# A change to a kernel

A Trainium2 kernel in Tile. Each change is traced through the code before it is run; then its result is given, and at the end why.

## The inputs

From the reference program:

~~~python
D_MODEL = 1024
BATCH = 1
SEQ = 512
DEPTH = 2
N_A_LAYERS = DEPTH // 2
N_B_LAYERS = DEPTH - N_A_LAYERS
MEM_LEN = 256
MEM_HEADS = 4
MEM_HEAD_DIM = 64
MEM_W = MEM_HEADS * MEM_HEAD_DIM
MIX_W = D_MODEL
MAIN_W = MIX_W - MEM_W
GLA_HEADS = 4
GLA_DV = MAIN_W // GLA_HEADS
GLA_DK = GLA_DV // 2
GLA_RANK = 16
GLA_GATE_NORM = 16.0
GLA_CHUNK = 16
NSA_HEADS = 12
NSA_GROUPS = 4
NSA_HEAD_DIM = MAIN_W // NSA_HEADS
NSA_REP = NSA_HEADS // NSA_GROUPS
CMP_BLOCK = 32
CMP_STRIDE = 16
CMP_HIDDEN = 128
SEL_BLOCK = 64
SEL_TOPK = 16
WINDOW = 512
Q_BLOCK = 64
REL_BUCKETS = 32
REL_MAX_DIST = 128
FFN_DIM = 2816
CONV_WIDTH = 3
EPS = 1e-6
GLA_SIZES = (GLA_HEADS * GLA_DK, GLA_HEADS * GLA_DK, GLA_HEADS * GLA_DV, GLA_HEADS * GLA_DV, GLA_RANK, MEM_W)
GLA_IN = sum(GLA_SIZES)
NSA_SIZES = (NSA_HEADS * NSA_HEAD_DIM, NSA_HEADS * 3, MEM_W)
NSA_IN = sum(NSA_SIZES)
SHARED_KV_W = 6 * NSA_GROUPS * NSA_HEAD_DIM
kernel_name = 'hybrid_gla_nsa_yoco_trunk'
~~~

The reference program's inputs, by name, type and shape:

~~~text
x: float32 [1, 512, 1024]
mem: float32 [1, 256, 1024]
norm_mix: float32 [2, 1024]
norm_mem: float32 [2, 1024]
w_mem_kv: float32 [2, 1024, 512]
w_out: float32 [2, 1024, 1024]
norm_ffn: float32 [2, 1024]
w_up: float32 [2, 1024, 5632]
conv_w: float32 [2, 3, 5632]
conv_b: float32 [2, 5632]
w_down: float32 [2, 2816, 1024]
gla_w_in: float32 [1, 1024, 2576]
gla_w_gate_up: float32 [1, 16, 384]
gla_b_gate: float32 [1, 384]
gla_out_norm: float32 [1, 192]
nsa_w_in: float32 [1, 1024, 1060]
kv_norm: float32 [1024]
w_kv_shared: float32 [1024, 1536]
cmp_pos: float32 [2, 32, 64]
cmp_w1: float32 [2, 2048, 128]
cmp_b1: float32 [2, 128]
cmp_w2: float32 [2, 128, 64]
cmp_b2: float32 [2, 64]
rel_bias: float32 [32, 12]
final_norm: float32 [1024]
~~~

## The kernel

This version passes the check below. Parts that the changes do not touch are left out, as marked.

~~~python
import math
from contextlib import ExitStack
import numpy as np
import concourse.bacc as bacc
import concourse.bass as bass
import concourse.tile as tile
from concourse import mybir
from concourse.bass_utils import run_bass_kernel_spmd
from concourse.masks import make_identity
F32 = mybir.dt.float32
FR = mybir.dt.float32r
AF = mybir.ActivationFunctionType
# ... lines 13 to 89 left out
    for l, slots in enumerate(((3, 1, 0, 2), (0, 1, 3, 2))):
# ... lines 91 to 110 left out
def shape_constants():
# ... lines 112 to 137 left out
    low = mask[:, :6].copy()
# ... lines 139 to 161 left out
class Ordered:
    def __init__(self, trunk, engine):
        self.trunk, self.engine, self.on, self.last = trunk, engine, False, None
    def __getattr__(self, name):
        f = getattr(self.engine, name)
        def call(*a, **kw):
            ins = f(*a, **kw)
            if self.last is not None:
                self.trunk.after(ins, self.last)
# ... lines 171 to 174 left out
class Trunk:
    def __init__(self, nc, tc, ctx, I, out, W):
        self.nc, self.tc, self.I, self.out, self.W = nc, tc, I, out, W
# ... lines 178 to 180 left out
        self.xp = P("xp", 8)
        self.wraw = P("wraw", 4)
# ... lines 183 to 202 left out
    def t(self, pool, shape, tag, dt=F32, bufs=None):
        self.n += 1
        kw = {} if bufs is None else {"bufs": bufs}
# ... lines 206 to 208 left out
    def setup(self):
        nc, I = self.nc, self.I
# ... lines 211 to 217 left out
        for a, b, c in ((-136, S, (0, 256)), (S, 2 * S, (256, 512)), (2 * S, 3 * S, None), (3 * S, 4 * S, (512, 1024)),
                        (4 * S, 5 * S, None), (5 * S, 6 * S, None), (6 * S, 8 * S, None)):
            nc.sync.dma_start(rows[:, n + a:n + b], I["xp"][:, 136 + a:136 + b])
            if c is not None:
                nc.sync.dma_start(raw[:, c[0]:c[1]], I["wp"][self.W["glak"][0]][:, c[0]:c[1]])
# ... lines 223 to 233 left out
    def copy(self, prev, n=1):
        for b, half in self.copies[:n]:
            ins = self.nc.sync.dma_start(self.quarter(self.qsum, b, 2 * half, 2), self.quarter(self.I["qd"], b, 2 * half, 2))
            self.after(ins, prev)
        del self.copies[:n]
    def pace(self, prev, n=1):
        src, dst, q = self.I["qd"], self.qsum, self.quarter
        for b, stage in self.jobs[:n]:
# ... lines 242 to 244 left out
            self.tc.add_manual_dep(ins.ins, prev.ins.name, mybir.DependencyInfo(mybir.DependencyClass.Sync, mybir.DependencyReason.DATA), reason="order")
# ... lines 246 to 262 left out
    def after(self, ins, prev):
        self.tc.add_manual_dep(ins.ins, prev.ins.name, mybir.DependencyInfo(mybir.DependencyClass.NoSync, mybir.DependencyReason.DATA),
                               reason="order")
# ... lines 266 to 273 left out
    def wget(self, i, gain=None, ks=range(KC), halves=False):
        nc = self.nc
        raw = self.wload(i)
        if gain is not None and len(ks) <= 4:
# ... lines 278 to 280 left out
            for r, k in enumerate(ks):
                o = slice(n * r, n * r + n)
                self.split_to(wh[:, o], wl[:, o], raw[:, o], self.gain(gain, k))
                if i == self.W["nsav"][3] and self.mem_scale:
                    self.after(self.high_ins, self.mem_scale)
            return wh, wl
        if gain is not None:
# ... lines 288 to 300 left out
        self.split_ins = nc.scalar.activation(wh, raw, AF.Copy)
# ... lines 302 to 308 left out
    def split_to(self, hi, lo, src, scale=None):
        act, dve = self.act, self.dve
        if scale is None:
            self.high_ins = act.activation(hi, src, AF.Copy)
            self.low_half = dve.tensor_tensor(out=lo, in0=src, in1=hi.bitcast(F32), op=ALU.subtract)
        else:
            self.high_ins = act.activation(hi, src, AF.Copy, scale=scale)
            dve.scalar_tensor_tensor(out=lo, in0=src, scalar=scale, in1=hi.bitcast(F32), op0=ALU.mult, op1=ALU.subtract)
    def split_x(self, gain, ks=range(KC)):
        for k in ks:
            self.x[k] = self.split(self.h[k], self.xp, [128, S], "x", scale=None if gain is None else self.gain(gain, k))
    def projA(self, ps, w, M=128, N=S, x=None, late=False, at=(), ks=range(KC)):
# ... lines 321 to 323 left out
        if late:
            steps.sort(key=lambda t: t[1] is wl)
        at = dict(at)
# ... lines 327 to 333 left out
    def stepsB(self, name, first, rows, N, banks, x, gain=None, ready=()):
        nc = self.nc
        for c in range(KC // rows):
            ks = range(rows * c, rows * c + rows)
            wh, wl = ready[c] if ready else self.wget(self.W[name][first + c], gain, ks)
            for r, k in enumerate(ks):
                xh, xl = x[k]
                a, b = wh[:, N * r:N * r + N], wl[:, N * r:N * r + N]
                for t, ps in enumerate(banks):
# ... lines 343 to 364 left out
    def rms_rows(self, N, tag):
# ... lines 366 to 369 left out
        self.nc.scalar.copy(self.rb, pb[:, :N])
# ... lines 371 to 393 left out
    def split_q(self, out, behind):
        for qd, hi, lo in out:
            self.split_to(hi, lo, qd)
            self.after(self.high_ins, behind)
# ... lines 398 to 411 left out
    def project_q(self, w, rb, pool, bufs=1, bank="acc"):
        ps = self.ps(bank)
        self.projA(ps, w)
        if bank == "sc":
            self.copy(self.move)
# ... lines 417 to 431 left out
    def mem_kv(self, l, keep, rows=None, late=None, ahead=None, behind=()):
        nc, I = self.nc, self.I
        mK = []
        with ExitStack() as own:
            if rows is None:
# ... lines 437 to 444 left out
            for m in range(2):
                w = self.wget(self.W[f"memk{l}"][m])
                if rows and m:
                    for c in range(2):
                        wv.append(self.wget(self.W[f"memv{l}"][c]))
                        for ins, prev in zip((self.split_ins, self.low_ins), behind):
                            self.after(ins, prev)
                self.projA(pk[m], w, N=MEM, x=mx, at=at[m])
                if l == 0:
                    self.copy(self.move)
# ... lines 455 to 471 left out
    def mem_att(self, qfs, pool, dup, mK, mV, mo, first, fill, act=False, close=None):
# ... lines 473 to 495 left out
        def turn(m, qt):
# ... lines 497 to 499 left out
            for hh in range(2):
# ... lines 501 to 503 left out
                eng = nc.vector.tensor_copy if hh else nc.scalar.copy
# ... lines 505 to 543 left out
    def gla_layer(self):
        nc, I, tc = self.nc, self.I, self.tc
        with ExitStack() as outer:
# ... lines 547 to 557 left out
            def keep(ins):
                if not fixed:
                    return
                if laid:
                    self.after(ins, laid[0])
# ... lines 563 to 569 left out
            with tc.tile_pool(name="glap", bufs=1) as pp:
# ... lines 571 to 579 left out
                early = [(wh, wl), self.wget(self.W["glaq"][0])]
                second = self.split_ins
                early.append(self.wget(self.W["glak"][1]))
                third = self.split_ins
# ... lines 584 to 586 left out
                def pe(ins):
                    if last:
                        self.after(ins, last[0])
# ... lines 590 to 604 left out
                for k in range(KC):
                    ins = self.sq_step(k, self.h[k], S)
                    self.after(ins, second if k < 4 else third)
                def queries_keys(i):
# ... lines 609 to 611 left out
                    else:
                        qp = self.ps("sc" if i == 3 else "acc")
                        self.projA(qp, self.wget(self.W[("glak", "glaq")[r]][j]))
                        if i > 3:
                            self.copy(self.move, 2)
# ... lines 617 to 633 left out
                self.after(nc.vector.tensor_scalar_mul(gnh, self.vec[:, V_GON:V_GON + 6], 0.5), ins)
# ... lines 635 to 649 left out
                with tc.tile_pool(name="memk0", bufs=1, side="right") as mk:
                    mK, mV = self.mem_kv(0, mk)
                    self.early_exp()
                    with tc.tile_pool(name="mema0", bufs=1, side="right") as mp:
                        qfs = [self.project_q(self.wget(self.W["glamq"][m]), rb, mp, bufs=2, bank="sc") for m in range(2)]
# ... lines 655 to 661 left out
                        def values():
                            for g, (rows, N) in enumerate(((2, 512), (4, 256))):
                                pv = [self.ps("acc" if t < 2 else "po") for t in range(4)]
                                for n, _ in enumerate(self.stepsB("glav", 4 * g, rows, N, pv, self.x)):
                                    if g == 0 and n % 8 == 4:
                                        decays(n // 8)
                                    if n % 8 == 0:
                                        self.copy(self.move)
# ... lines 670 to 681 left out
            with tc.tile_pool(name="glac", bufs=2) as cp:
# ... lines 683 to 690 left out
                def gates():
                    for f in range(6):
                        wh, wl = self.wget(self.W["glag"][f])
# ... lines 694 to 713 left out
                def parts(f, dst):
                    if main[f] is None:
                        main[f] = (self.t(self.xp, [128, S], "xh", FR), self.t(self.xp, [128, S], "xl", FR))
                    self.split_to(main[f][0][:, dst], main[f][1][:, dst], sgT[f][:, dst])
# ... lines 718 to 738 left out
                def front(c, h, E):
# ... lines 740 to 754 left out
                    nc.scalar.copy(C[:64, :64], C[:64, 64:])
                    nc.scalar.copy(C[:64, 64:], pa[:64, 448:])
# ... lines 757 to 765 left out
                def turned(h, E, po):
                    tr(po[:, 384:384 + DK], E[:, 8, h % 2, :], self.ident[:DK, :DK])
                    kT = self.t(cp, [128, DK], "kT")
                    nc.scalar.copy(kT, po[:, 384:384 + DK])
# ... lines 770 to 778 left out
                def results(c, h, po, ss):
                    vv = v[:, c, DV * h:DV * h + DV]
                    nc.scalar.copy(vv, po[:, :DV])
# ... lines 782 to 790 left out
                ws, banks = {}, {}
                L, R = slice(0, 256), slice(256, 512)
                def rows(m, k, cs, first=False, last=False):
                    o = slice(128 * k, 128 * k + 128)
                    (wh, wl), (xh, xl) = ws[m], main[k]
                    for i, (a, b) in enumerate(((wh, xh), (wl, xh), (wh, xl))):
                        mm(banks[m][:, cs], a[:, o], b[:, cs], start=first and i == 0, stop=last and i == 2)
                        yield
                def leads():
                    for m in range(3):
                        ws[m] = self.wget(self.W["out0"][m])
                        banks[m] = self.ps("acc" if m < 2 else "sc")
# ... lines 803 to 823 left out
                for P in range(8):
# ... lines 825 to 837 left out
                    self.copy(laid[0])
                    for n in range(13 if P < 6 else 9 if nxt else 8):
                        if n in some:
                            turn(*some[n], "sc")
                        if nxt and n == max(some, default=0):
                            tots[nxt] = products(nxt // 2, nxt % 2, Es[nxt])
                            if P:
                                ins = norm((P - 1) // 2, (P - 1) % 2, sums[(P - 1) // 2])
                                self.after(ins, done[0])
                        fill(1)
                    if not nxt:
                        self.after(norm(3, 0, sums[3]), merged[0])
# ... lines 850 to 865 left out
                    else:
                        finish()
                        turn(5, (0, 1))
                        for f in range(6):
                            parts(f, L)
                        fill(6)
                for f in range(3):
                    ins = turn(f, (2, 3))
                    parts(f, R)
                fill(24)
                self.after(norm(3, 1, sums[3]), ins)
                for f in range(3, 6):
                    turn(f, (2, 3))
                    parts(f, R)
# ... lines 880 to 885 left out
                for m in range(3):
# ... lines 887 to 889 left out
                    self.residual(m, banks[m], 4)
            self.w_out(0, main, 3, 0)
    def w_out(self, l, main, first=0, lead=3, marks=()):
        nc = self.nc
        def part(m, ks):
            wh, wl = ws[m]
            for k in ks:
                o = slice(128 * k, 128 * k + 128)
                for i, (a, b) in enumerate(((wh, main[k][0]), (wl, main[k][0]), (wh, main[k][1]))):
                    self.move = nc.tensor.matmul(banks[m], a[:, o], b, start=k == 6 and i == 0, stop=k == 5 and i == 2)
        ws, banks = {}, {}
        for m in range(lead):
            ws[m] = self.wget(self.W[f"out{l}"][m])
            for ins, prev in zip((self.split_ins, self.low_ins), marks[m] if marks else ()):
                self.after(ins, prev)
            banks[m] = self.ps("acc" if m < 2 else "sc")
            part(m, (6, 7))
        for m in range(first, 8):
            if m >= lead:
                ws[m] = self.wget(self.W[f"out{l}"][m])
                for ins, prev in zip((self.split_ins, self.low_ins), marks[m] if m < len(marks) else ()):
                    self.after(ins, prev)
                banks[m] = self.ps("acc")
# ... lines 913 to 916 left out
            self.copy(self.move)
            self.residual(m, banks[m], 4 + l)
    def conv(self, l, j, half, u, dst, parts=("act", "dve")):
# ... lines 920 to 922 left out
        if "act" in parts:
            self.conv_ins = self.act.activation(dst, u, AF.Identity, scale=tap(2), bias=tap(3))
        if "dve" in parts:
            for i in (1, 2):
                self.dve.scalar_tensor_tensor(out=dst[:, i:], in0=u[:, :S - i], scalar=tap(2 - i), in1=dst[:, i:], op0=ALU.mult, op1=ALU.add)
    def up(self, l, pool, rows, us, fill, gate, pe, ahead, space=None, seven=None):
# ... lines 929 to 931 left out
        if fast:
            E, O, T, V, W4 = slice(0, 256), slice(256, 512), {}, [], []
# ... lines 934 to 938 left out
        def forms(n):
# ... lines 940 to 961 left out
            else:
# ... lines 963 to 965 left out
                V[:] = [self.t(space, [128, 2, 256], "sums")]
        def pairs(js):
            act, dve = self.act, self.dve
            ops, mms = seven
            wp, up, qd, qs, q = self.I["wp"], self.W[f"up{l}"], self.I["qd"], self.qsum, self.quarter
# ... lines 971 to 979 left out
            def load():
                if not items:
                    return
                parts = items.pop(0)
                if parts[0] in (0, 1, 2):
                    raws.append((parts[0], ahead[0](parts[0])))
                    return
                n, c = sum(src.shape[-1] for src in parts), 0
# ... lines 988 to 992 left out
                for src in parts:
# ... lines 994 to 1017 left out
            def step(j, half, u, dst, *parts):
                self.conv(l, j, half, u, dst, parts)
                if "act" in parts:
                    if l or j < js[-1]:
                        self.pace(self.conv_ins, int(l or half or j % 2))
                    if l == 0 and j % 2 and j < js[-1]:
                        self.copy(self.conv_ins)
# ... lines 1025 to 1038 left out
            for j in js:
# ... lines 1040 to 1051 left out
                v2, = V
# ... lines 1053 to 1072 left out
                act.copy(v, A)
# ... lines 1074 to 1108 left out
        def back():
# ... lines 1110 to 1115 left out
            def some(prev):
                if turns:
                    ins = nc.gpsimd.dma_start(*turns.pop(0))
                    self.tc.add_manual_dep(ins.ins, prev.ins.name, mybir.DependencyInfo(mybir.DependencyClass.Sync, mybir.DependencyReason.DATA), reason="order")
            return some
        for j in range(NJ):
# ... lines 1122 to 1134 left out
            w = [ready.pop(0) if ready else self.wget(self.W[f"up{l}"][2 * j])]
            pu[0] = self.ps("acc")
            if j == RAW:
                w.append(self.wget(self.W[f"up{l}"][2 * j + 1]))
# ... lines 1139 to 1143 left out
                for k in range(KC):
                    if l == 0 and k == 5:
                        ready.append(self.wget(self.W[f"up{l}"][2 * j + 2]))
                        nc.vector.tensor_tensor(out=us[0], in0=pu[0], in1=self.rb, op=ALU.mult)
                    self.x[k] = self.split(rows[k], self.xp, [128, S], "x", scale=None if fast else self.gain(4 + l, k))
            else:
                mm(0, range(KC))
                fill(j, 0)
                w.append(ready.pop(0) if ready else self.wget(self.W[f"up{l}"][2 * j + 1]))
# ... lines 1153 to 1168 left out
            self.copy(self.conv_ins)
# ... lines 1170 to 1178 left out
    def ffn_features(self, l):
        nc, tc, T = self.nc, self.tc, NJ // 2
        E, O = slice(0, 256), slice(256, 512)
# ... lines 1182 to 1184 left out
        banks, ops, last = {}, {}, []
# ... lines 1186 to 1202 left out
        def parts(s, w=None):
            if s in made:
                return
            made.add(s)
            q, k, n = steps[s]
            w = raw(s) if w is None else w
            wh, wl = (self.t(self.wsp, [128, 1024], t, FR).rearrange("p (k c) -> p k c", k=2)[:, :n] for t in ("wh", "wl"))
            self.split_to(wh, wl, w)
            if q in (1, 2):
                b = [t[:, k:k + n] for t in (B11 if q == 1 else B21)]
            else:
                b = self.t(ap, [128, 4, S], "rows", FR, bufs=2)
                b = [b[:, 2 * i].rearrange("p (k t) -> p k t", k=2)[:, :n] for i in range(2)]
                self.split_to(*b, (B22 if q == 3 else T4)[:, k:k + n])
            ops[s] = wh, wl, *b
        def step(s, fs=range(4)):
            q, k, n = steps[s]
            wh, wl, h, lo = ops[s]
            for kk in range(n):
                product(banks[q], wh[:, kk], wl[:, kk], h[:, kk], lo[:, kk], q == 1 and k + kk == 0, k + kk == T - 1, fs)
        with ExitStack() as stack:
# ... lines 1224 to 1267 left out
            def mms(p, qs):
                if not banks:
                    banks.update({5: two("sc"), 7: two("po"), 6: two("pt")})
                for q in qs:
                    product(banks[q], *ops[p][q], *toks[p][q], p == 0, p == T - 1)
# ... lines 1273 to 1287 left out
            back = self.up(l, pool, rows, [us[:, half] for half in range(2)], fill, gate, pe, (raw, parts), ap, (ops, mms))
            N, Q = len(steps), (T + 1) // 2
            x = [None] * KC
            def square(m, c):
                if m == 4:
                    self.sqacc = self.t(self.tmp, [128, S], "sqacc", bufs=1)
                    nc.scalar.activation(self.sqacc, self.h[m], AF.Square)
                    return
                sq = self.t(self.tmp, [128, S], "sq", bufs=2)
                nc.scalar.activation(sq[:, c], self.h[m][:, c], AF.Square)
                add(self.sqacc[:, c], self.sqacc[:, c], sq[:, c])
            def row(m, c):
                if x[m] is None:
                    x[m] = [self.t(self.xp, [128, S], "x" + t, FR) for t in "hl"]
                self.split_to(x[m][0][:, c], x[m][1][:, c], self.h[m][:, c])
                square(m, c)
            def plus(m, c, b, op=add):
                v = hs[:, m:m + 2, c]
                op(v, v, b.rearrange("p (a t) -> p a t", a=2))
            banks[1] = banks[2] = two("acc")
            banks[4], banks[3] = banks[7], banks[5]
            for fs in ((0, 1), (2, 3)):
                step(0, fs)
                step(1, fs)
                parts(2 + fs[0] // 2)
            back = back()
            hs = self.hs
            late = []
            for s in range(2, N - 2):
                q = steps[s][0]
                parts(s + 2)
                if s == 2:
                    weights(T - 1)
                step(s)
                if s > 2 or l:
                    back(last[0])
                if s % 2 and 7 <= s < N // 2 + 4:
                    self.copy(last[0])
                if s == 3:
                    mms(T - 1, (6, 7, 5))
                    V, W = [], [self.t(pool, [128, S], "hc0", bufs=3) for _ in range(2)]
                    for i in range(2):
                        nc.scalar.copy(W[i], banks[5][i])
                        add(W[i], banks[7][i], W[i])
                if late:
                    late.pop(0)()
                if s % Q == Q - 1:
                    for f in late:
                        f()
                    if q == 1:
                        V = [self.t(pool, [128, S], t, bufs=n) for t, n in (("hc0", 3), ("hc1", 2))]
                        for i in range(2):
                            nc.scalar.copy(V[i], banks[1][i])
                            sub(V[i], banks[6][i], V[i])
                            sub(W[i], V[i], W[i])
                        late = [lambda m=m, c=c, b=b, f=f: plus(m, c, b, f) for m, c, b, f in
                                ((4, O, W[0], add), (6, O, W[1], add), (4, E, V[0], add), (6, E, V[1], add), (0, O, V[0], sub), (2, O, V[1], sub))]
                    elif q == 4:
                        late = [lambda i=i: plus(4 + 2 * i, E, banks[7][i], sub) for i in range(2)] + [lambda m=m: row(m, L) for m in range(4, 8)]
                    elif q == 3:
                        late = [lambda i=i: (plus(2 * i, O, banks[5][i]), row(2 * i, O), row(2 * i + 1, O)) for i in range(2)]
            for i in range(2):
                for s in range(N - 2, N):
                    step(s, (2 * i, 2 * i + 1))
                plus(2 * i, E, banks[2][i])
                for m in (2 * i, 2 * i + 1):
                    row(m, E)
            self.x = x
    def ffn_seven(self, l):
        nc, tc, T, I = self.nc, self.tc, NJ // 2, self.I
        E, O = slice(0, 256), slice(256, 512)
        L, R = slice(0, 512), slice(512, 1024)
        sub = lambda out, a, b: self.dve.tensor_tensor(out=out, in0=a, in1=b, op=ALU.subtract)
        add = lambda out, a, b: self.dve.tensor_tensor(out=out, in0=a, in1=b, op=ALU.add)
        banks, ops, last = {}, {}, []
        two = lambda tag: [self.ps(tag) for _ in range(2)]
        def pe(ins):
            if last:
                tc.add_manual_dep(ins.ins, last[0].ins.name, mybir.DependencyInfo(mybir.DependencyClass.NoSync, mybir.DependencyReason.DATA), reason="order")
            last[:] = [ins]
        def product(bank, h, lo, bh, bl, first, stop, half=(0, 1), c=slice(0, 512)):
            for i in half:
# ... lines 1370 to 1376 stand in the diff
        steps = [(q, k, min(2, T - k)) for q in (1, 3, 4, 2) for k in range(0, T, 2)]
        def stream(q, k, n):
            w = self.t(self.wraw, [128, 1024], "wraw").rearrange("p (k c) -> p k c", k=2)[:, :n]
# ... lines 1380 to 1386 stand in the diff
            q, k, n = steps[s]
# ... lines 1388 to 1393 stand in the diff
                a = self.t(ap, [128, 4, S], "rows", FR, bufs=2)
                a = [a[:, 2 * i].rearrange("p (k t) -> p k t", k=2)[:, :n] for i in range(2)]
                self.split_to(*a, (S4 if q == 3 else A22)[:, k:k + n])
            ops[s] = *a, bh, bl
        def step(s, half=(0, 1), c=slice(0, 512)):
            q, k, n = steps[s]
            h, lo, bh, bl = ops[s]
            for kk in range(n):
                product(banks[q], h[:, kk], lo[:, kk], bh[:, kk], bl[:, kk], q == 1 and k + kk == 0, k + kk == T - 1, half, c)
        def turn(t, half):
            pt = self.ps("pt")
            for k in range(4):
                pe(nc.tensor.transpose(pt[:, 128 * k:128 * k + 128], self.h[4 * half + k][:, 128 * t:128 * t + 128], self.ident))
            out = y[t][half]
            if t < 2 and half == 0:
                nc.scalar.copy(out, pt)
            else:
                (sub if t > 1 and not half else add)(out, pt, W[t - 2] if t > 1 and half else V[t % 2])
            if t > 1 and half:
                squares(t, 1)
                gained(t)
        def squares(t, half):
            jk = self.t(self.tmp, [128, 512], "rb", bufs=1)
            nc.scalar.activation(jk, y[t][half], AF.Square, accum_out=ss[:, t, half:half + 1])
        def gained(t):
            nc.vector.tensor_tensor(out=y[t][1], in0=y[t][1], in1=gb[1], op=ALU.mult)
        def power(t0, n):
            r = rc[:, t0:t0 + n]
            nc.vector.scalar_tensor_tensor(out=r, in0=ss[:, t0:t0 + n, 0], scalar=1.0 / D, in1=pre[:, t0:t0 + n], op0=ALU.mult, op1=ALU.add)
            nc.gpsimd.tensor_tensor(out=r, in0=r, in1=self.mhalf[:, :n], op=ALU.pow)
        def before(t0, n):
            nc.vector.tensor_scalar(pre[:, t0:t0 + n], ss[:, t0:t0 + n, 1], 1.0 / D, EPS, op0=ALU.mult, op1=ALU.add)
        def put(t, cs=(slice(0, 512),)):
            r = rc[:, t:t + 1]
            rows = self.out[128 * t:128 * t + 128, :]
            for c in cs:
                nc.vector.scalar_tensor_tensor(out=y[t][0][:, c], in0=y[t][0][:, c], scalar=r, in1=gb[0][:, c], op0=ALU.mult, op1=ALU.mult)
                nc.sync.dma_start(rows[:, c], y[t][0][:, c])
            nc.scalar.activation(y[t][1], y[t][1], AF.Copy, scale=r)
            nc.scalar.dma_start(rows[:, R], y[t][1])
# ... lines 1434 to 1440 stand in the diff
                    sub(y[i][1], y[i][1], banks[5][i])
                    squares(i, 1)
                    gained(i)
                elif q == 4:
                    add(y[2 + i][0], banks[7][i], y[2 + i][0])
                    squares(2 + i, 0)
            if q == 3:
                before(0, 2)
            elif q == 4:
                before(2, 2)
                power(2, 2)
                put(2)
                put(3)
        def end(mms, weights, back):
            N, Q = len(steps), (T + 1) // 2
            tile = lambda tag: self.t(self.xp, [128, S], tag)
            gb[:], W[:], V[:] = ([tile(tag) for _ in range(2)] for tag in ("xh", "xl", "xl"))
            for i in range(2):
                nc.scalar.dma_start(gb[i], self.I["fg"][:, S * i:S * i + S].to_broadcast([128, S]))
            banks[1] = banks[2] = two("acc")
            banks[3], banks[4] = banks[5], banks[7]
            turns = [(0, 1), (1, 1), (2, 1), (3, 1), (2, 0), (3, 0), (0, 0), (1, 0)]
            for i in range(2):
                step(0, (i,))
                step(1, (i,))
                parts(2 + i)
            back = back()
            back(last[0])
            for s in range(2, N - 3):
                q = steps[s][0]
                late = s == Q - 1
                b = raw(s + 2) if late else parts(s + 2)
                if s == 2:
                    weights(T - 1)
                step(s)
                if s > 2 or l:
                    back(last[0])
                if s == 3:
                    mms(T - 1, (5, 7))
                    for i in range(2):
                        nc.scalar.copy(W[i], banks[5][i])
                        add(W[i], banks[7][i], W[i])
                    mms(T - 1, (6,))
                    y[:] = [[tile("xl" if t == 0 else "xh") for _ in range(2)] for t in range(4)]
                if s >= Q and turns:
                    turn(*turns.pop(0))
# ... lines 1487 to 1493 stand in the diff
            whole, order = slice(0, 512), []
            def dve(ins):
                if order:
                    self.after(ins, order[0])
                order[:] = [ins]
            own = self.ps("po")
            def ending(s):
                q, k, n = steps[s]
                h, lo, bh, bl = ops[s]
                for kk in range(n):
                    for i, (a, b) in enumerate(((h, bh), (h, bl), (lo, bh))):
                        pe(nc.tensor.matmul(own[:, cs[1]], a[:, kk, 128:256], b[:, kk, cs[1]], start=s == N - 3 and kk + i == 0,
                                            stop=k + kk == T - 1 and i == 2))
            def plus(t, c, bank):
                dve(nc.vector.tensor_tensor(out=y[t][0][:, c], in0=bank[:, c], in1=y[t][0][:, c], op=ALU.add))
            def closing(t, c, a, bank=None):
                plus(t, c, banks[2][t] if bank is None else bank)
                jk = self.t(self.tmp, [128, 512], "rb", bufs=1)
                if bank is None:
                    nc.scalar.activation(jk[:, c], y[t][0][:, c], AF.Square, accum_out=a)
                else:
                    dve(nc.vector.tensor_tensor_reduce(out=jk[:, c], in0=y[t][0][:, c], in1=y[t][0][:, c], scale=1.0 / D, scalar=pre[:, 1:2],
                                                       op0=ALU.mult, op1=ALU.add, accum_out=a))
                dve(nc.vector.tensor_tensor(out=z[t][:, c], in0=y[t][0][:, c], in1=gb[0][:, c], op=ALU.mult))
            def factor(t, a, r):
                dve(nc.vector.scalar_tensor_tensor(out=r, in0=a, scalar=1.0 / D, in1=pre[:, t:t + 1], op0=ALU.mult, op1=ALU.add))
            def rooted(t):
                r = rc[:, t:t + 1]
                nc.gpsimd.tensor_tensor(out=r, in0=r, in1=self.mhalf[:, :1], op=ALU.pow)
            def closed(t):
                r = rc[:, t:t + 1]
                rows = self.out[128 * t:128 * t + 128, :]
                for c in cs:
                    dve(nc.vector.tensor_scalar_mul(z[t][:, c], z[t][:, c], r))
                    nc.sync.dma_start(rows[:, c], z[t][:, c])
                nc.scalar.activation(y[t][1], y[t][1], AF.Copy, scale=r)
                nc.scalar.dma_start(rows[:, R], y[t][1])
            for s in range(N - 3, N):
                step(s, (0,))
            for s in range(N - 3, N):
                step(s, (1,), cs[0])
            for s in range(N - 3, N):
                ending(s)
            closing(0, whole, ss[:, 0, 0:1])
            factor(0, ss[:, 0, 0:1], rc[:, 0:1])
            rooted(0)
            closing(1, cs[0], ss[:, 5, 0:1])
            plus(1, cs[1], banks[2][1])
            closed(0)
            factor(1, ss[:, 5, 0:1], pre[:, 1:2])
            closing(1, cs[1], rc[:, 1:2], own)
            rooted(1)
            closed(1)
        with ExitStack() as stack:
            ap = stack.enter_context(tc.tile_pool(name=f"acts{l}", bufs=1))
            self.t(ap, [128, 56], "pad")
            A11, A12 = ([self.t(ap, [128, T, 256], f"a{q}{c}", FR) for c in "hl"] for q in (11, 12))
            A22, S4 = (self.t(ap, [128, T, 256], t) for t in ("a22", "s4"))
            rows = [self.t(ap, [128, 4, S], "rows", bufs=2) for _ in range(2)]
            us = self.t(ap, [128, 2 * S], "us").rearrange("p (a t) -> p a t", a=2)
            self.factors(l, ap)
            with tc.tile_pool(name=f"up{l}", bufs=2) as pool:
                def weights(p):
                    e, o = self.formed(l, p, pool if p == T - 1 else None)
                    vh, vl = (self.t(self.tmp, [128, S], "sq", FR, bufs=2) for _ in range(2))
                    if p < T - 1:
                        wh, wl = (self.t(self.wsp, [128, 1024], t, FR) for t in ("wh", "wl"))
                        self.split_to(wh, wl, e)
                        ops[p] = {5: (wh[:, L], wl[:, L]), 7: (wh[:, R], wl[:, R]), 6: (vh, vl)}
                    else:
                        t1, t3 = ([self.t(q, [128, S], t, FR, bufs=n) for t, n in a] for q, a in
                                  ((self.tmp, (("sqacc", 1), ("rb", 1))), (pool, (("hc0", 3), ("hc1", 2)))))
                        self.split_to(*t1, e[:, L])
                        self.split_to(*t3, e[:, R])
                        ops[p] = {5: t1, 7: t3, 6: (vh, vl)}
                    self.split_to(vh, vl, o)
                def gate(j, a, b, silu=True):
                    p, odd = divmod(j, 2)
                    if silu:
                        self.act.activation(a, a, AF.Silu)
# ... lines 1574 to 1599 left out
                def mms(p, qs):
                    if not banks:
                        banks.update({5: two("sc"), 7: two("po"), 6: two("pt")})
                    for q in qs:
                        product(banks[q], *toks[p][q], *ops[p][q], p == 0, p == T - 1)
                even, toks = [], {}
                u = [us[:, half] for half in range(2)]
                back = self.up(l, pool, rows, u, fill, gate, pe, (raw, parts), ap, (ops, mms))
                end(mms, weights, back)
    def bias_rows(self, f, g, j):
        nc, I, spans = self.nc, self.I, self.W["spans"]
# ... lines 1611 to 1615 left out
        for k, a, n in spans[4 * j - 8:4 * j - 4] if j > 1 else ():
            ins = nc.scalar.activation(vs[:, 512 + a:512 + a + n], rel[:, k:k + 1].to_broadcast([12, n]), AF.Copy, scale=-1.0)
            self.after(ins, self.conv_ins)
        if j == 1:
            self.after(ins, self.conv_ins)
# ... lines 1621 to 1623 left out
    def nsa_layer(self):
        nc, I, tc = self.nc, self.I, self.tc
        GKV, GMIX = 6, 1
        with ExitStack() as outer:
# ... lines 1628 to 1630 left out
            V = self.t(pool, [128, 4, 8, 64], "V")
# ... lines 1632 to 1638 left out
            after = self.after
            ms = ExitStack()
            mk = ms.enter_context(tc.tile_pool(name="memk1", bufs=1, side="right"))
            with tc.tile_pool(name="nsap", bufs=2) as pp:
                T = [self.t(pp, [128, 4, S], f"T{j}", bufs=1) for j in range(2)]
# ... lines 1644 to 1659 left out
                for n, k in enumerate(order):
                    if n % 2 == 0:
                        wh, wl = self.wget(self.W["kvc"][k // 2], GKV, (k, k + 1))
# ... lines 1663 to 1697 left out
                def keys():
                    for br, name in enumerate(("ks", "kw")):
                        pk = [self.ps("po" if br else "acc") for _ in range(2)]
                        for k in range(KC):
                            if k % 4 == 0:
                                wh, wl = self.wget(self.W[name][k // 4], GKV, range(k, k + 4))
                            xh, xl = self.x[k]
                            for m in range(2):
                                ws = slice(256 * (k % 4) + 128 * m, 256 * (k % 4) + 128 * m + 128)
                                for i, (u, w_) in enumerate(((wh, xh), (wl, xh), (wh, xl))):
                                    ins = nc.tensor.matmul(pk[m], u[:, ws], w_, start=k + i == 0, stop=k == KC - 1 and i == 2)
                                    if (k % 4, m, i) == (2, 0, 0):
                                        self.copy(ins)
# ... lines 1711 to 1716 left out
                        for m, kf in enumerate(kfs):
                            ins = nc.vector.tensor_tensor(out=kf, in0=pk[m], in1=rb, op=ALU.mult)
                            if br:
                                after(ins, done)
# ... lines 1721 to 1728 left out
                def last_product(j, hid):
# ... lines 1730 to 1736 left out
                    else:
# ... lines 1738 to 1740 left out
                        for g in range(4):
                            hh = g // 2
                            r = slice(32 * hh, 32 * hh + 32)
                            for u in range(2):
# ... lines 1745 to 1747 left out
                                after(ins, self.low_ins)
                done = None
                for j in range(2):
                    if j == 0:
                        w1 = [self.t(pool, [128, S], f"mo{m}{c}") for m in range(2) for c in "hl"]
                        for i in range(4):
                            nc.sync.dma_start(w1[i], I["wp"][self.W["cmpw10"][i // 2]][:, S * (i % 2):S * (i % 2) + S])
                    else:
                        w1 = [t[:, S * i:S * i + S] for t in [self.wload(self.W["cmpw11"][c]) for c in range(2)] for i in range(2)]
                    TP = []
                    for i in range(2):
# ... lines 1759 to 1762 left out
                        if j and i:
                            after(ins, done)
# ... lines 1765 to 1779 left out
                    after(nc.vector.tensor_scalar_mul(hb, b1, 0.5), clear)
# ... lines 1781 to 1795 left out
                mK, mV = self.mem_kv(1, mk, (mpl, mx), lambda: last_product(1, hid), lambda: wq.append(self.wget(self.W["nsamq"][0], GMIX, halves=True)), (shifted, done))
# ... lines 1797 to 1805 left out
            def pe(ins):
                if last:
                    after(ins, last[0])
# ... lines 1809 to 1811 left out
            def project(a):
                wh, wl = self.wget(self.W["nsaq"][a], GMIX)
                if a > 1:
                    after(self.split_ins, self.mem_exp if a == 2 else turned[2 * a - 6])
# ... lines 1816 to 1872 left out
            def compressed(a):
# ... lines 1874 to 1901 left out
                turned[13] = nc.scalar.copy(PcTs[a % 2], pt[:, :256].rearrange("p (u t) -> p u t", u=2))
# ... lines 1903 to 1905 left out
            with ms:
                wp = outer.enter_context(tc.tile_pool(name="nsaw", bufs=1))
                mp = ms.enter_context(tc.tile_pool(name="mema1", bufs=1, side="right"))
                qfs = [self.project_q(wq.pop() if m == 0 else self.wget(self.W["nsamq"][m], GMIX), rb, mp, bufs=2) for m in range(2)]
                def values():
                    pv = [self.ps("acc" if t < 2 else "po") for t in range(4)]
                    yield from self.stepsB("nsav", 0, 2, 512, pv, self.x, GKV)
                    for t in range(4):
                        src = pv[t].rearrange("p (a d) -> p a d", d=64)
                        if t % 2:
                            nc.vector.tensor_scalar_mul(V[:, t], src, rc[:, t:t + 1])
                        else:
                            nc.scalar.activation(V[:, t], src, AF.Copy, scale=rc[:, t:t + 1])
# ... lines 1919 to 1946 left out
            with tc.tile_pool(name="nsac", bufs=2) as cp:
                o = [self.t(cp, [128, S], f"o{a}", bufs=1) for a in range(3)]
                PcTs += [self.t(cp, [128, 2, 128], f"PcT{i}", bufs=1) for i in range(2)]
                def weights_t(s):
                    a, qts = steps[s]
                    for hh in range(2):
                        for qt in qts:
# ... lines 1954 to 1956 left out
                            for brs in ((0, 1),) if qt < 2 else ((0,), (1,)):
# ... lines 1958 to 1961 left out
                                eng = nc.vector.tensor_copy if qt == 1 or qt == 3 and brs[0] else nc.scalar.copy
# ... lines 1963 to 1970 left out
                def values(*ss):
# ... lines 1972 to 1975 left out
                    for qt in qts:
                        ts = slice(128 * qt, 128 * qt + 128)
                        T = [PTs.pop((a, qt, hh)) for hh in range(2)]
                        for hh in range(2):
                            mm(po[64 * hh:64 * hh + 64, ts], vcz[a // 3][:, 1 - qt % 2, hh, :], PcTs[a % 2][:, 1 - qt // 2, :], start=True, stop=False)
                        for br in range(2):
                            for kt in range(qt + 1):
                                for hh in range(2):
                                    g = (a + 6 * hh) // 3
                                    mm(po[64 * hh:64 * hh + 64, ts], V[:, kt, 4 * br + g, :], T[hh][:, br, 128 * kt:128 * kt + 128],
                                       start=False, stop=br == 1 and kt == qt)
                        if qt == 2:
                            if a < 3:
                                nc.scalar.copy(o[a], po)
# ... lines 1990 to 1994 left out
                for s, (a, qts) in enumerate(steps):
# ... lines 1996 to 2002 left out
                    for i in range(6):
# ... lines 2004 to 2013 left out
                        if i == 3:
                            self.copy(last[0], 2 if s in (2, 4) else 1)
# ... lines 2016 to 2021 left out
                        if s == 11 and i == 0:
                            main[2] = self.split(o[2], self.xp, [128, S], "x")
                            after(self.high_ins, turned[13])
                            after(self.low_half, turned[12])
# ... lines 2026 to 2044 left out
    I = {n: nc.dram_tensor(f"in_{n}", a.shape, mybir.dt.from_np(a.dtype), kind="ExternalInput").ap() for n, a in arrays.items()}
# ... lines 2046 to 2054 left out
~~~

## The check

Each version is built for the chip and then run in the instruction-level simulator with its race detector on. The run must end, and the outputs must be finite and agree with the reference within bounds. A version can fail by a data race, a semaphore race, a deadlock, NaN or inf, wrong values, a read of memory that it has not written, or a refusal by the build. The simulator fills memory that was never written with NaN and refuses most reads of bytes that still belong to an earlier tile. Tile gives a tile its slot at its first write; tiles of one tag take their slots in the order in which the code first writes them, while other ready work may be reordered; a deadlock over slots is found when the kernel is built.

## Change 1, to the kernel above

~~~diff
--- before.py
+++ after.py
@@ -1370,7 +1370,7 @@
                 ts = slice(128 * i, 128 * i + 128)
                 for n, (a, b) in enumerate(((h, bh), (h, bl), (lo, bh))):
                     pe(nc.tensor.matmul(bank[i][:, c], a[:, ts], b[:, c], start=first and n == 0, stop=stop and n == 2, skip_group_check=True))
-        V, W, gb, y = [], [], [], []
+        V, W, gb, y, ends = [], [], [], [], []
         ss = self.t(self.small, [128, 24, 2], "yss", bufs=1)
         pre = self.t(self.small, [128, 4], "ypre", bufs=1)
         rc = self.t(self.small, [128, 4], "yrc", bufs=1)
@@ -1380,7 +1380,7 @@
             nc.sync.dma_start(w, self.strip(self.qsum if q == 4 else self.I["qd"], self.downb(l, k), n, {1: 0, 3: 2, 4: 3, 2: 3}[q]))
             return w
         raw, made = lambda s: stream(*steps[s]), set()
-        def parts(s, b=None):
+        def parts(s, b=None, prev=None):
             if s in made:
                 return
             made.add(s)
@@ -1388,6 +1388,8 @@
             b = raw(s) if b is None else b
             bh, bl = (self.t(self.wsp, [128, 1024], t, FR).rearrange("p (k c) -> p k c", k=2)[:, :n] for t in ("wh", "wl"))
             self.split_to(bh, bl, b)
+            if prev is not None:
+                self.after(self.split_ins, prev)
             if q in (1, 2):
                 a = [t[:, k:k + n] for t in (A11 if q == 1 else A12)]
             else:
@@ -1434,7 +1436,7 @@
         def after(q):
             for i in range(2):
                 if q == 1:
-                    nc.scalar.copy(V[i], banks[1][i])
+                    ends[:] = [nc.scalar.copy(V[i], banks[1][i])]
                     sub(V[i], banks[6][i], V[i])
                     sub(W[i], V[i], W[i])
                 elif q == 3:
@@ -1487,7 +1489,7 @@
                 if s % Q == Q - 1:
                     after(q)
                 if late:
-                    parts(s + 2, b)
+                    parts(s + 2, b, ends[0])
             parts(N - 1)
             cs = [slice(256 * c, 256 * c + 256) for c in range(2)]
             z = [self.t(self.tmp, [128, S], "sq", bufs=2) for _ in range(2)]
~~~

### Trace

1. The hunks, in order.
   - `ends` joins the list of closures. It is Python state only.
   - `parts` gains `prev`.
   - After `self.split_to(bh, bl, b)`, `parts` calls `self.after(self.split_ins, prev)` when `prev` is given. This is a scheduling edge, with no memory touched.
   - In `after(q)`, branch q == 1, `ends[:]` records the ScalarE copy of `banks[1][i]` into `V[i]`.
   - In `end`, the late call becomes `parts(s + 2, b, ends[0])`.
   - No tile, tag, shape, bank or index changes.

2. Is the late call reached? FFN_DIM 2816 over 128 gives 22 row blocks, so T = NJ // 2 = 11 if NJ is 22. Each q in (1, 3, 4, 2) has k = 0, 2, 4, 6, 8, 10, which is 6 steps, so N = 24 and Q = (11 + 1) // 2 = 6. The loop `range(2, N - 3)` runs s from 2 to 20. `late = s == Q - 1` holds at s = 5 only.
   - First trips, s = 2 to 4: `parts(4)`, `parts(5)` and `parts(6)` run with prev None, so the new lines are skipped.
   - At s = 5: `raw(7)`, `step(5)`, then `s % Q == Q - 1` calls `after(1)`, then `parts(7, b, ends[0])`.
   - At s = 20 late is false, and the trip is as before.

3. Is `ends[0]` defined at that point? At s = 5, `q = steps[5][0]` is 1, so `after(1)` fills `ends` for i = 0 and then i = 1. `ends[0]` is the copy of `banks[1][1]` into `V[1]`. The name is live, and there is no index error.

4. Does the early return skip the edge? `if s in made: return` would need 7 in `made`. The printed calls made 2 and 3 (`parts(2 + i)`), then 4, 5 and 6. The printed `load` handles only 0, 1 and 2 from `ahead`. Some lines of `up` are left out, but the printed ones give no 7, so the new `if prev is not None` is executed.

5. Which instruction is `self.split_ins`? `split_to` with scale None sets `self.high_ins = act.activation(hi, src, AF.Copy)` and `self.low_half = ...`. It does not set `split_ins`. The printed assignment is in `wget`: `self.split_ins = nc.scalar.activation(wh, raw, AF.Copy)`. Elsewhere the code reads `split_ins` straight after a `wget`, and `high_ins` straight after a `split_to` or `split`, so the two names are separate.

6. Which `wget` ran last? The `end` body calls none in its printed lines; its weights come through `stream`, `formed` and `split_to`. Before it, `self.up(...)` holds `w = [ready.pop(0) if ready else self.wget(self.W[f"up{l}"][2 * j])]` and `self.wget(self.W[f"up{l}"][2 * j + 1])`. So `split_ins` is the high-part split of an up-projection weight, traced long before step 5. If the unseen lines of `up` change which up weight it is, it is still an earlier split.

7. What direction has the edge? `after(ins, prev)` calls `add_manual_dep(ins.ins, prev.ins.name, ...)`, making ins wait for prev. So the old weight split must be issued after the copy into `V[1]`. NoSync records an order only, but the order still binds the scheduler.

8. Does the copy depend on that split? The copy reads `banks[1][1]`, written by `step(0)` to `step(5)`. These multiply `A11[:, k:k + n]`, the activations of the up projection for all of T. The `pu` matmuls of the up projection read the `wh` that the split writes.
   - The chain is: split → wh → up matmul → order from `pe` → product matmuls into bank 1 → copy into `V[1]`.
   - The PE order from `pe` places the step products after the earlier matmuls.
   - The new edge closes it: copy → split. That is a cycle.

9. Could the scheduling of the split precede the edge? Scheduling is done on leaving the TileContext, after every instruction and edge has been recorded, so the edge counts against an unscheduled graph. The split can never become ready, and neither can its dependents.

10. Had the edge been on `high_ins`, would the order be consistent? The `bh` split at s = 7 comes after the copies in the trace, so it would be. The attribute is what makes the difference. Data hazards in SBUF and PSUM are untouched, since the diff adds no access.

11. Weighing: the cycle is certain on every schedule and is met at build, before any value is computed. A complaint by the builder about an edge to a later instruction is possible, but it would be the same fault. The forecast is a deadlock.

Verdict before the run: it deadlocks (chance of passing: 4 in 100).

### Result

The version deadlocked.

~~~text
DeadlockException: Deadlock detected!
Tile more_1870_10665 (needed by I-10666, InstDMACopy from kernel.py::995) is waiting for a slot of tag 'more' of pool 'up1' (bufs=1); all of that tag's slots are held by more_1843_10498.
Tile half_1867_10604 (needed by I-10605, InstDMACopy from kernel.py::995) is waiting for a slot of tag 'half' of pool 'up1' (bufs=2); all of that tag's slots are held by half_1839_10489, half_1855_10541.
Tile xh_2103_12470 (needed by I-12476, InstDMACopy from kernel.py::1461) is waiting for a slot of tag 'xh' of pool 'xp' (bufs=8); all of that tag's slots are held by xh_1783_10211, xh_1785_10215, xh_1787_10219, xh_1789_10223, xh_1791_10227, xh_1793_10231, xh_1795_10235, xh_1797_10239.
Tile wraw_1840_10491 (needed by I-10492, InstDMACopy from kernel.py::995) is waiting for a slot of tag 'wraw' of pool 'wraw' (bufs=4); all of that tag's slots are held by wraw_1825_10416, wraw_1836_10482, wraw_1837_10484, wraw_1838_10486.
If the tiles on a line above must be live at the same time, raise bufs= for their tag or give some of them another tag.
  line 2054, in kernel: nc = build(arrays, index)
  line 2049, in build: with tile.TileContext(nc) as tc, ExitStack() as ctx:
~~~

## Trying a fix

Steps 5 to 8 found this fault: `split_to` never sets `split_ins`, so the edge lands on an up weight's split. The four starved tags, 'more', 'half', 'xh' and 'wraw', are likely held by tiles whose last uses wait behind that split. The edge belongs on `high_ins`, which the preceding `split_to` has just set.

~~~diff
--- before.py
+++ after.py
@@ -1390,5 +1390,5 @@
             self.split_to(bh, bl, b)
             if prev is not None:
-                self.after(self.split_ins, prev)
+                self.after(self.high_ins, prev)
             if q in (1, 2):
                 a = [t[:, k:k + n] for t in (A11 if q == 1 else A12)]
~~~

`high_ins` is then the ScalarE split of step 7's weights, traced after the copy into `V[1]`, so the edge runs forward and no cycle remains. The copy reads bank 1, which steps 0 to 5 finish without step 7's parts. The ScalarE copy of `banks[1][1]` waits on nothing that needs the new `wh`. No access, tile or slot is added. The remaining risk is a left-out line of `split_to`'s callers or an order edge of the wrapped engine. Chance of passing: 93 in 100.

The patched version passed the check.

The run confirms that moving the edge to `high_ins` removes the deadlock; the patched version was not run on a chip. The patch cures the fault and keeps the whole change: the high-part split of step 7's weights now waits for the copy into `V[1]`, which the edge of change 1 did not make it do. The first try already passed, so no second fault showed. Which tile waits behind the old split stayed a guess at left-out lines. The printed code shows no other place to mend.

## Why change 1 failed

An ordering edge must not make an instruction wait for one that already depends on it, whether through data, through a tile's slot or through a recorded order. The rule follows from how `after(ins, prev)` binds the scheduler: even a NoSync edge must be met before `ins` can be placed.

Before the change, `parts` added no edge after its `split_to`. The splits were ordered by their data, their slots and the engine order alone, and all of these run forward.

On a chip. The build stops while the instructions are being ordered, so no program exists and nothing reaches a chip.

The trace in hindsight. The forecast was right. Steps 5 to 8 decided it. In step 1, `ends` joins a line of empty lists, not of closures; nothing rests on that.

The recount agrees: 4 × 6 = 24 steps, Q = 6, s from 2 to 20, late at s = 5 only.

Steps 2, 6 and 8 lean on unprinted lines: NJ = 22, the exact weight whose split is stored, and the middle of the path. The deadlock bears out that the edge was recorded, and the traceback at `with tile.TileContext(nc) as tc` agrees with step 9 that scheduling happens on leaving the context. Step 10 is borne out as well, since the patched version with `high_ins` passed. The possible different builder complaint in step 11 did not occur.

To carry over. When an ordering edge is added through a "last instruction" attribute, check which helper assigns that attribute and whether the call just above it is that helper. A stale name can put the edge on an earlier instruction and close a cycle that shows up as exhausted tile slots elsewhere.
